# A change to a kernel

A Trainium2 kernel in Tile. Each change is traced through the code before it is run; then its result is given, and at the end why.

## The inputs

From the reference program:

~~~python
D_MODEL = 1024
BATCH = 1
SEQ = 256
DEPTH = 2
A_HEADS = 4
A_DK = 128
A_DV = 256
A_QK = A_HEADS * A_DK
A_V = A_HEADS * A_DV
GATE_SOFT_CAP = 15.0
B_HEADS = 8
B_DK = 128
B_DV = 128
B_WIDTH = B_HEADS * B_DK
CONV_K = 4
CHUNK = 64
D_FF = ((8 * D_MODEL // 3 + 255) // 256) * 256
DEEPNORM_ALPHA = (2.0 * DEPTH) ** 0.25
DEEPNORM_BETA = (8.0 * DEPTH) ** -0.25
LN_EPS = 1e-5
RMS_EPS = 1e-6
IN_SIZES = (A_QK, A_QK, A_V, A_V, A_HEADS, A_HEADS, 3 * B_WIDTH, B_WIDTH, B_HEADS, B_HEADS, D_MODEL, D_MODEL)
N_IN = sum(IN_SIZES)
SPLIT_POINTS = tuple(int(v) for v in np.cumsum(IN_SIZES)[:-1])
HEAD_DIM = 64
D_RNN = D_MODEL // 2
H_RNN = D_RNN // HEAD_DIM
RNN_BLOCK = D_RNN // H_RNN
CONV_W = 4
RG_C = 8.0
H_FOX = (D_MODEL // 2) // HEAD_DIM
FOX_W = H_FOX * HEAD_DIM
H_SB = D_MODEL // HEAD_DIM
SB_W = H_SB * HEAD_DIM
D_FF_2 = 11 * D_MODEL // 4
Q_BLOCK = 128
N_EVEN = (DEPTH + 1) // 2
N_ODD = DEPTH // 2
HY_IN = 2 * D_RNN + 3 * FOX_W + H_FOX
HY_MIX = D_RNN + FOX_W
def setup_inputs(seed=0):
    out = dict(first_inputs(seed))
    for name, value in second_inputs(seed + 1).items():
        if name != "x":
            out[name + "_2"] = value
    return out
def setup_inputs(seed=0):
    import zlib
    import numpy as np
    out = dict(_drawn_inputs(seed))
    spreads = {}
    factors = {'b_igate': 8.0,
     'g_mlstm_norm': 49.804,
     'g_gdn_norm': 8.0,
     'rg_conv_b_2': 3.22,
     'rg_gate_b_2': 23.084,
     'fox_qk_norm_2': 4.15}
    for name, (base, spread) in spreads.items():
        noise = np.random.default_rng([zlib.crc32(name.encode()), seed]).standard_normal(out[name].shape)
        drawn = base * np.exp(spread * noise) if base else spread * noise
        out[name] = jnp.asarray(drawn.astype(out[name].dtype))
    for name, factor in factors.items():
        out[name] = (out[name] * factor).astype(out[name].dtype)
    return out
~~~

## The kernel

This version passes the check below. Parts that the changes do not touch are left out, as marked.

~~~python
import math
from contextlib import ExitStack
import concourse.bass as bass
from concourse import mybir
from concourse.masks import make_identity
F32 = mybir.dt.float32
F32R = mybir.dt.float32r
BF16 = mybir.dt.bfloat16
AF = mybir.ActivationFunctionType
ALU = mybir.AluOpType
AX = mybir.AxisListType
PSUM = bass.MemoryType.PSUM
DRAM = bass.MemoryType.DRAM
P = 128
T = 256
D = 1024
KD = D // P
DFF = 2816
FFN_BLOCKS = [(512 * j, 512) for j in range(5)] + [(2560, 256)]
DEPTH = 2
# ... lines 21 to 24 left out
def bc(ap, axis, n):
    a = ap.unsqueeze(axis)
    shape = list(a.shape)
    shape[axis] = n
    return a.to_broadcast(shape)
class Task:
    def __init__(self, gen):
        self.gen, self.due, self.after, self.done = gen, 0.0, (), False
class XT:
    def __init__(self, hl):
        self.hl, self.ready = hl, [None, None]
class Net:
    RAW_BUFS = 4
    W_BUFS = 8
# ... lines 39 to 44 stand in the diff
        self.nc = nc = tc.nc
        self.n = 0
        self.clock, self.tasks, self.pumping = 0.0, [], False
        self.later, self.early = [], []
        self.cp = es.enter_context(tc.tile_pool(name="const", bufs=1))
        self.wp = es.enter_context(tc.tile_pool(name="weights", bufs=1))
        self.xp = es.enter_context(tc.tile_pool(name="xs", bufs=1))
        self.pp = es.enter_context(tc.tile_pool(name="psum", bufs=1, space=PSUM))
        self.dp = es.enter_context(tc.tile_pool(name="bounce", bufs=2, space=DRAM))
        self.x = []
        for m in range(2):
            t = self.cp.tile([P, D], F32, name=f"x{m}")
# ... lines 57 to 59 left out
    def spawn(self, gen):
        t = Task(gen)
        self.step(t)
        if not t.done:
            self.tasks.append(t)
        return t
# ... lines 66 to 92 left out
    def wait(self, *ts):
        ts = [t for t in ts if t is not None]
        while not all(t.done for t in ts):
            self.pump()
            if all(t.done for t in ts):
                break
            self.clock = min(t.due for t in self.tasks if not t.after)
    def mm(self, out, lhsT, rhs, start=True, stop=True):
        n = 1
        for d in rhs.shape[1:]:
            n *= d
        self.clock += n * (4 if rhs.dtype == F32 else 1) / 2400.0
        self.nc.tensor.matmul(out, lhsT, rhs, start=start, stop=stop)
    def tp(self, out, src, ident=None):
        self.clock += src.shape[0] * 2 / 2400.0
        self.nc.tensor.transpose(out, src, self.ident if ident is None else ident)
    def pool(self, name, side=None):
        return self.tc.tile_pool(name=name, bufs=1, side=side, reuse_waits="tile")
    def banks(self, **n):
        self.nbanks = dict(n, pg=3)
        self.ph = self.tc.tile_pool(name="banks", bufs=1, space=PSUM, reuse_waits="tile")
        return self.ph
# ... lines 115 to 117 left out
    def tile(self, pool, shape, tag, bufs=1, dt=F32, pad=None):
        return pool.tile(shape, dt, tag=tag, bufs=bufs, name=self.nm(tag), padded_shape=pad)
    def ps(self, shape, tag="acc"):
        pool = self.pp if tag == "pg" else self.bp
        return self.tile(pool, shape, tag, self.nbanks[tag], pad=[P, 512] if len(shape) == 2 else None)
    def consts(self):
        nc, cp = self.nc, self.cp
        self.ident = cp.tile([P, P], F32, name="ident")
        make_identity(nc, self.ident)
        self.identr = cp.tile([P, P], F32R, name="identr")
        nc.vector.tensor_copy(self.identr, self.ident)
# ... lines 129 to 136 stand in the diff
            for name, step, cm, base in masks:
                tmp = mp.tile([P, P], F32, name=name + "_t")
                r = cp.tile([P, P], F32R, name=name)
                nc.vector.memset(tmp, 0.0)
                nc.gpsimd.affine_select(tmp, tmp, [[step, P]], ALU.is_ge, NEG, base, cm)
                nc.vector.tensor_copy(r, tmp)
                setattr(self, name, r)
        blk = cp.tile([P, P // 16], F32, name="blk")
# ... lines 145 to 147 left out
        self.even, self.odd, self.nodd = (cp.tile([P, 1], F32, name=w) for w in ("even", "odd", "nodd"))
        nc.vector.tensor_reduce(self.even, blk[:, 0::2], axis=AX.X, op=ALU.add)
# ... lines 150 to 153 left out
        self.zero = cp.tile([P, 1], F32, name="zero")
# ... lines 155 to 172 left out
    def ahead(self, n=None):
        n = len(self.later) if n is None else n
        self.early += [self.wload(s) for s in self.later[:n]]
        self.later = self.later[n:]
# ... lines 177 to 189 left out
        self.mm(ps, a[1], b[0], start=start, stop=False)
        self.mm(ps, a[0], b[0], start=False, stop=False)
        self.mm(ps, a[0], b[1], start=False, stop=stop)
        self.pump()
    def tok(self, xT, wk, m):
        self.wait(xT.ready[m])
        n = wk[0][0].shape[1]
        ps = self.ps([P, n], "pg")
# ... lines 198 to 201 left out
    def feat(self, xT, wk, j):
        self.wait(*xT.ready)
        ps = self.ps([P, T], "pg")
        for k, w in enumerate(wk):
            ws = [t[:, j * P:(j + 1) * P] for t in w]
            self.mm3(ps, ws, [t[:, k] for t in xT.hl], k == 0, k == len(wk) - 1)
        return ps
    def feat2(self, xT, wk, j):
        self.wait(*xT.ready)
        ps = self.ps([P, 2, T], "pg")
# ... lines 212 to 216 left out
    def to_T(self, src, nblk, m, xT, kb, scale=None, delay=0.0, tag="tr"):
        yield delay
        for q in range(0, nblk, 4):
            nb = min(4, nblk - q)
# ... lines 221 to 225 left out
    def split(self, ps, out, scale=None):
# ... lines 227 to 234 left out
    def new_T(self, pool=None, tag="xT"):
        return XT([self.tile(pool or self.xp, [P, KD, T], tag + s, dt=F32R) for s in ("h", "l")])
    def rsqrt(self, out, v, scale=None, eps=None):
# ... lines 238 to 242 left out
        shape = list(out.shape)
# ... lines 244 to 246 left out
        nc.gpsimd.tensor_tensor(out, out, mh.to_broadcast(shape), op=ALU.pow)
# ... lines 248 to 267 left out
        xT = self.new_T()
# ... lines 269 to 283 left out
        xT = self.new_T()
# ... lines 285 to 287 left out
    def ffn(self, xT, w_up, w_down, finish, fp):
        nc = self.nc
        acc = [[self.ps([P, 512]) for n in range(2)] for m in range(2)]
        nb = len(FFN_BLOCKS)
        extra = (fp, self.FFN_EXTRA, 0)
        def down(j, m, st):
            hT, dw = st
            self.wait(hT.ready[m])
            kt = FFN_BLOCKS[j][1] // P
            for k in range(kt):
                hs = [t[:, k, m * P:(m + 1) * P] for t in hT.hl]
                for n in range(2):
                    self.mm3(acc[m][n], hs, dw[n][k], j == 0 and k == 0, j == nb - 1 and k == kt - 1)
# ... lines 301 to 307 stand in the diff
                    nc.scalar.activation(sg[:, :w], self.tok(xT, gw, m), AF.Silu)
                    nc.vector.tensor_tensor(sg[:, :w], sg[:, :w], self.tok(xT, uw, m), op=ALU.mult)
                    hT.ready[m] = self.spawn(self.to_T(sg, w // P, m, hT, 0, delay=1.5))
            else:
                for i in range(0, w // P, 2):
                    pg, pu = [self.feat2(xT, ws, i) for ws in (gw, uw)]
                    sg = self.tile(fp, [P, 2, T], "sg", 2)
# ... lines 315 to 326 stand in the diff
            finish(m, acc[m])
    def first_ffn(self, l, xT, rms):
        nc, a = self.nc, self.a
        with self.pool("ffn") as fp, self.banks(acc=4, tr=1) as self.bp:
# ... lines 331 to 333 left out
            def fin(m, acc):
                nonlocal nxt
                for n in range(2):
                    xs = self.x[m][:, n * 512:(n + 1) * 512]
                    nc.vector.scalar_tensor_tensor(xs, xs, ALPHA, acc[n], op0=ALU.mult, op1=ALU.add)
# ... lines 339 to 343 left out
    def first_mix(self, l, xT):
        nc, a = self.nc, self.a
        w_in = a["w_in"][l]
        with self.pool("mix") as mp, self.banks(acc=3, tr=2) as self.bp:
# ... lines 348 to 351 left out
            with self.pool("mlstm") as pm:
                va = self.mlstm_v(xT, w_in, pm)
                gt = self.gates(l, xT, w_in, mp, pa, pm)
# ... lines 355 to 359 left out
                self.wait(t_a)
            eb = ExitStack()
            pm = eb.enter_context(self.pool("branches"))
            haT = self.mlstm_out(l, xT, w_in, gt, num, mp, pm)
            self.wait(t_0)
# ... lines 365 to 370 left out
            self.wait(t_1)
            es.close()
            with self.pool("out", "right") as pb:
                yT, wo = self.branch_b(l, xT, w_in, hbT, y, mp, pb)
# ... lines 375 to 377 left out
    def gates(self, l, xT, w_in, mp, pa, pm):
        nc, a = self.nc, self.a
        V, S = nc.vector, nc.scalar
        mm = nc.tensor.matmul
        tl = self.tile
        bias = tl(mp, [P, 24], "bias24")
# ... lines 384 to 386 left out
        coef = tl(mp, [P, 12], "coef")
        V.memset(coef[:, 0:4], -1.0)
        nc.gpsimd.dma_start(out=coef[:, 4:12], in_=a["a_log"][l].partition_broadcast(P))
        S.activation(coef[:, 4:12], coef[:, 4:12], AF.Exp)
        V.tensor_scalar(coef[:, 4:12], coef[:, 4:12], -1.0, None, op0=ALU.mult)
        cwr = tl(pa, [96, P], "cv", 3, pad=[96, T])
        nc.gpsimd.dma_start(out=cwr, in_=a["conv_w"][l].rearrange("j (b p) -> (j b) p", p=P))
        pc = self.ps([P, 96], "tr")
        self.tp(pc, cwr, self.ident[:96, :96])
        cw = tl(mp, [P, 96], "cw")
        V.tensor_copy(cw, pc)
        wsm = self.wsmall([w_in[:, 3072:3080], w_in[:, 7176:7192]],
                          [tl(pa, [P, KD, 24], "cv", 3, pad=[P, KD, 32])] +
# ... lines 400 to 413 stand in the diff
    def few(self, xT, wk, pool, tag, bufs):
        n = wk[0][0].shape[1]
        self.wait(*xT.ready)
        ps = self.ps([n, T], "pg")
        for k, w in enumerate(wk):
            self.mm3(ps, w, [t[:, k] for t in xT.hl], k == 0, k == KD - 1)
        f = self.tile(pool, [n, T], tag, bufs, pad=[P, T])
        self.nc.vector.tensor_copy(f, ps)
        return f
    def few_rows(self, f):
        n = f.shape[0]
        pt = self.ps([P, 2, n], "tr")
        for m in range(2):
            self.tp(pt[:, m], f[:, m * P:(m + 1) * P], self.ident[:n, :n])
        return pt
    def gate_chain(self, pf, bias, sm, coef, t, mp, pm):
        nc = self.nc
        V, S, mm = nc.vector, nc.scalar, self.mm
        yield 1.0
        V.tensor_tensor(sm, self.few_rows(pf), bc(bias, 1, 2), op=ALU.add)
        cap, beta, sa, lg, cs = (t[k] for k in ("cap", "beta", "sa", "lg", "cs"))
        S.activation(cap, sm[:, :, 0:8], AF.Tanh, scale=1.0 / 15.0)
        V.tensor_scalar(cap, cap, 15.0, None, op0=ALU.mult)
        S.activation(beta, sm[:, :, 8:16], AF.Tanh, scale=0.5)
        V.tensor_scalar(beta, beta, 0.5, 0.5, op0=ALU.mult, op1=ALU.add)
        V.tensor_scalar(sa[:, :, 0:4], cap[:, :, 4:8], -1.0, None, op0=ALU.mult)
# ... lines 440 to 476 stand in the diff
        nc.vector.scalar_tensor_tensor(t, x, -1.0, x, op0=ALU.mult, op1=ALU.max)
        nc.scalar.activation(t, t, AF.Exp, scale=-1.0)
        nc.scalar.activation(t, t, AF.Ln, bias=1.0)
        nc.vector.scalar_tensor_tensor(out, x, 0.0, t, op0=ALU.max, op1=ALU.add)
    def conv2silu(self, out, ps, cw, blk, pool):
# ... lines 482 to 485 left out
        for s in (1, 2, 3):
            nc.vector.scalar_tensor_tensor(c[:, s:], ps[:, :T - s], w[3 - s], c[:, s:], op0=ALU.mult, op1=ALU.add)
        nc.scalar.activation(out, c, AF.Tanh, scale=0.5)
        nc.vector.scalar_tensor_tensor(out, out, 1.0, c, op0=ALU.add, op1=ALU.mult)
    def gdn_keys(self, hg, xT, w_in, gt, pa):
        tl = self.tile
# ... lines 492 to 496 left out
    def key_rows(self, g, i, ps, cw, blk, pa):
        S = self.nc.scalar
# ... lines 499 to 501 left out
        pt = self.ps([P, 2, P], "tr")
        for m in range(2):
            self.tp(pt[:, m], k2[:, m * P:(m + 1) * P])
        S.copy(g["ktok"][:, :, i], pt)
        junk = self.tile(pa, [P, P], "junk", 1, BF16)
        for m in range(2):
            S.activation(junk, pt[:, m], AF.Square, accum_out=g["ss"][:, m, i:i + 1])
    def gdn_inverse(self, hg, gt, g, ts, pa):
# ... lines 510 to 529 stand in the diff
        for m in range(2):
            V.tensor_tensor(ktok[:, m], ktok[:, m], bc(ss[:, m], 2, P), op=ALU.mult)
        yield 4.0
        for m in range(2):
            pt = self.ps([P, 4, P], "tr")
            for i in range(4):
                self.tp(pt[:, i], ktok[:, m, i])
            S.copy(knT[:, :, m * P:(m + 1) * P], pt)
            yield 0.7
        V.tensor_tensor(ktok[:, 0], ktok[:, 0], bc(kdec[:, h0:h0 + 4], 2, P), op=ALU.mult)
# ... lines 540 to 579 left out
    def gdn_vq(self, hg, xT, w_in, gt, g, pa):
        tl = self.tile
        h0 = hg * 4
# ... lines 583 to 590 left out
    def value_rows(self, g, i, ps, cw, blk, pa):
# ... lines 592 to 594 left out
        pt = self.ps([P, 2, P], "tr")
# ... lines 596 to 604 left out
        pq = self.ps([P, 2], "tr")
# ... lines 606 to 608 left out
    def doubling(self, g, m, pa):
        nc = self.nc
        V, S, tl, mm = nc.vector, nc.scalar, self.tile, self.mm
# ... lines 612 to 619 left out
        rows = [slice(32 * j, 32 * j + 32) for j in range(4)]
        yield 0.8
        py = self.ps([P, 4, 16])
# ... lines 623 to 637 left out
        py = self.ps([P, 4, 32])
# ... lines 639 to 662 left out
        py = self.ps([P, 4, 64])
# ... lines 664 to 674 left out
    def gdn_solve(self, hg, gt, g, og, pa):
        nc = self.nc
        V, S, tl, mm = nc.vector, nc.scalar, self.tile, self.mm
        h0 = hg * 4
        beta, eg, fo = (gt[k] for k in ("beta", "eg", "fo"))
# ... lines 680 to 682 left out
        ktok, knT, E, De, vt, qT, fq = (g[k] for k in ("ktok", "knT", "E", "De", "vt", "qT", "fq"))
        self.rsqrt(fq, fq, eps=4.0 * RMS_EPS)
        V.tensor_scalar(fq, fq, P ** -0.5, None, op0=ALU.mult)
        for m in range(2):
# ... lines 687 to 690 left out
            V.tensor_tensor(E[:, m], E[:, m], pa_, op=ALU.mult)
# ... lines 692 to 694 left out
        for m in range(2):
            b4 = bc(beta[:, m, h0:h0 + 4], 2, P)
            if m:
                e4 = bc(eg[:, h0:h0 + 4], 2, P)
                pk = self.ps([P, 4, P])
                for i in range(4):
                    mm(pk[:, i], knT[:, i, P:T], S0[:, i])
                tmp = tl(pa, [P, 4, P], "tmp")
                V.tensor_tensor(tmp, pk, e4, op=ALU.mult)
                V.tensor_tensor(vt[:, 1], vt[:, 1], tmp, op=ALU.subtract)
                yield (ts[1],), 2.4
            pz = self.ps([P, 4, P])
            for i in range(4):
                mm(pz[:, i], De[:, m * 4 + i], vt[:, m, i])
            vn = tl(pa, [P, 4, P], "vn")
            V.tensor_tensor(vn, pz, b4, op=ALU.mult)
            yield 1.6
            if m == 0:
                pS = self.ps([P, 4, P])
                for i in range(4):
                    mm(pS[:, i], ktok[:, 0, i], vn[:, i])
                S0 = tl(pa, [P, 4, P], "S0")
                S.copy(S0, pS)
            po = self.ps([P, 4, P])
# ... lines 719 to 735 left out
        V.tensor_tensor(so, so, fq, op=ALU.mult)
        V.tensor_tensor(so, so, fq, op=ALU.mult)
# ... lines 738 to 748 left out
    def mlstm_qk(self, xT, w_in, pm):
        qaT = self.tile(pm, [P, 4, T], "qaT")
        kaT = self.tile(pm, [P, 4, T], "kaT")
        for c0, dst, sc in ((0, qaT, P ** -0.5), (512, kaT, 1.0)):
            w = self.wload(w_in[:, c0:c0 + 512])
            for i in range(4):
                self.nc.scalar.mul(dst[:, i], self.feat(xT, w, i), sc)
        return qaT, kaT
# ... lines 757 to 776 stand in the diff
            V.tensor_tensor(W, W, pss, op=ALU.mult)
            yield 2.0
            for m in range(2):
                pn = self.ps([P, T + 1])
                mm(pn, W[:, m * P:(m + 1) * P], va[:, 0, h], start=True, stop=m == 0)
                if m:
                    mm(pn, W[:, T:], va[:, 1, h], start=False, stop=True)
# ... lines 784 to 789 left out
        V.tensor_tensor(fh, fh, enm, op=ALU.max)
        V.reciprocal(fh, fh)
        V.tensor_tensor(msq, msq, fh, op=ALU.mult)
        V.tensor_tensor(msq, msq, fh, op=ALU.mult)
        self.rsqrt(msq, msq, 1.0 / T, RMS_EPS)
        V.tensor_tensor(fh, fh, msq, op=ALU.mult)
        V.tensor_scalar(fh, fh, 0.5, None, op0=ALU.mult)
    def gate(self, xT, wg, m, mp):
        t = self.tile(mp, [P, 512], "ga", 6)
        self.nc.scalar.activation(t, self.tok(xT, wg, m), AF.Tanh, scale=0.5)
        return t
    def mlstm_out(self, l, xT, w_in, gt, num, mp, pm):
        nc, a = self.nc, self.a
        V, tl = nc.vector, self.tile
        fh = gt["fh"]
# ... lines 805 to 824 left out
        t = self.tile(mp, [P, 2, T], "ga", 6)
        self.nc.scalar.activation(t, self.feat2(xT, wg, i), AF.Tanh, scale=0.5)
# ... lines 827 to 836 left out
    def gdn_out(self, l, xT, w_in, gt, og, solved, mp, pm):
        nc, a = self.nc, self.a
        V, S, tl = nc.vector, nc.scalar, self.tile
        fo = gt["fo"]
        gg = self.bcast_row(pm, a["g_gdn_norm"][l], "gh", P)
        V.tensor_scalar(gg, gg, 0.5, None, op0=ALU.mult)
        hbT = self.new_T(pm, "haT")
        ts = []
        def rows(n, m, t3):
# ... lines 846 to 864 left out
    def branch_b(self, l, xT, w_in, hbT, y, mp, pb):
        nc, a = self.nc, self.a
        V = nc.vector
        yT = self.new_T(pb, "yT")
# ... lines 869 to 871 left out
        for j, t in enumerate(gs):
# ... lines 873 to 876 left out
            if j == 1:
                wo = self.wo_load(a["w_out"][l], pb, 4)
        return yT, wo
    def mix_out(self, l, yT, wo, pb):
        a, V = self.a, self.nc.vector
        g = self.bcast_row(pb, a["ln1_g"][l], "lng", D)
        b = self.bcast_row(pb, a["ln1_b"][l], "lnb", D)
        xT, fill = self.next_input(None, pb)
# ... lines 885 to 890 left out
        self.mixed(yT, [(k, None) for k in range(KD)], wo, fin, 2, 2)
        return xT
    def run(self, phases, xT=None):
        self.later = phases[0][1]
        self.ahead()
        xT = xT or self.x_T()
# ... lines 897 to 899 left out
    def ffn2(self, l, i, xT, rms, out=None):
# ... lines 901 to 914 left out
    def wo_load(self, w, fp, extra):
        return [self.wload(w[:, n * 512:(n + 1) * 512], (fp, extra, max(0, 8 - extra - 4 * n))) for n in range(2)]
    def mixed(self, yT, parts, wo, finish, late, first):
        self.ahead()
        ps = {}
        def run(m, n, ks):
            if (m, n) not in ps:
                ps[m, n] = self.ps([P, 512], "pg")
            for j in ks:
                k, task = parts[j]
                self.wait(task)
# ... lines 926 to 934 left out
    def mixed_add(self, yT, parts, wo, rms, fp):
        xT, fill = self.next_input(rms, fp)
        def fin(m, ps):
            for n in range(2):
                xs = self.x[m][:, n * 512:(n + 1) * 512]
                self.nc.vector.tensor_tensor(xs, xs, ps[n], op=ALU.add)
            fill(m, 2.0)
        self.mixed(yT, parts, wo, fin, self.LATE, 3)
        return xT
    def pv(self, Pm, v, h, fp):
        pt = self.ps([P, 3, P], "tr")
        for j in range(3):
            self.tp(pt[:, j], Pm[:, j * P:(j + 1) * P])
        PT = self.tile(fp, [P, 3, P], "PT", 2)
        self.nc.scalar.copy(PT, pt)
        yield 1.2
        po = self.ps([P, 2, 64], "tr")
        vs = [v[:, m, h * 64:(h + 1) * 64] for m in range(2)]
        self.mm(po[:, 0], PT[:, 0], vs[0])
        self.mm(po[:, 1], PT[:, 1], vs[0], start=True, stop=False)
        self.mm(po[:, 1], PT[:, 2], vs[1], start=False, stop=True)
        return po
    def scores(self, ps, qT, kT, c, add):
        r = slice(64 * c, 64 * c + 64)
        for m, o in ((0, 0), (1, P)):
            n = (m + 1) * P
            self.mm(ps[:, o:o + n], qT[r, m * P:(m + 1) * P], kT[r, :n], start=True, stop=False)
            add(ps[:, o:o + n], m)
    def lanes(self, n, heads):
        ts = []
        for i, g in enumerate(heads):
            ts.append(self.spawn(self.chain(ts[i - n] if i >= n else None, g)))
        return ts
    def chain(self, before, g):
        yield (before,), 0.0
        yield from g
    def hybrid(self, l, xT, rms):
        nc, a, tl = self.nc, self.a, self.tile
        V, S = nc.vector, nc.scalar
# ... lines 974 to 980 stand in the diff
                                                    (("r", F32), ("h", F32R), ("l", F32R))])
            qk = [tl(fp, [P, 4, T], f"qkT{j}") for j in range(2)]
            ts = []
            for m in range(2):
# ... lines 985 to 994 stand in the diff
                ps = self.feat(xT, w, i)
                S.activation(xc[:, i], ps, AF.Identity, scale=rc[:, 12 + i:13 + i], bias=rc[:, 16 + i:17 + i])
                for s in (1, 2, 3):
                    j = 3 - s
                    V.scalar_tensor_tensor(xc[:, i, s:], ps[:, :T - s], rc[:, 4 * j + i:4 * j + i + 1], xc[:, i, s:],
                                           op0=ALU.mult, op1=ALU.add)
                if i == 0:
                    self.wait(*ts)
                    has_v = Task(None)
# ... lines 1004 to 1011 stand in the diff
            has_v.done = True
# ... lines 1013 to 1022 stand in the diff
        for r0, nme, pat, n in ((0, "rg_conv_w_2", "j (b p) -> (j b) p", 16), (20, "rg_gate_b_2", "j (b p) -> (j b) p", 8)):
            nc.gpsimd.dma_start(out=rr[r0:r0 + n], in_=a[nme][0].rearrange(pat, p=P))
        for r0, nme in ((16, "rg_conv_b_2"), (28, "rg_lambda_2")):
            nc.gpsimd.dma_start(out=rr[r0:r0 + 4], in_=a[nme][0].rearrange("(b p) -> b p", p=P))
# ... lines 1027 to 1033 stand in the diff
        sp = tl(fp, [P, 4], "sp")
        nl = tl(fp, [P, 4], "nl")
        V.tensor_scalar(nl, rc[:, 28:32], -1.0, None, op0=ALU.mult)
        self.softplus(sp, nl, fp, [P, 4])
        V.tensor_scalar(c["sp4"], sp, 4.0, None, op0=ALU.mult)
        V.tensor_scalar(c["nsp4"], sp, -4.0, None, op0=ALU.mult)
        nc.gpsimd.memset(gw, 0.0)
        for g in range(2):
            for h in range(2):
                r = slice(64 * h, 64 * h + 64)
                src = a["rg_gate_w_2"][0, g].rearrange("(b c) i j -> c i b j", c=2)[h]
                nc.gpsimd.dma_start(out=gw[r, g, :, r], in_=src)
        for j in range(2):
            for h in range(2):
                nc.gpsimd.dma_start(out=qkg[64 * h:64 * h + 64, j:j + 1],
                                    in_=a["fox_qk_norm_2"][0, j].rearrange("(d o) -> d o", o=1))
        V.tensor_scalar(qkg[:, 0:1], qkg[:, 0:1], 0.125, None, op0=ALU.mult)
# ... lines 1051 to 1064 stand in the diff
        p3 = ps.rearrange("p (h c) -> p h c", c=64)
        nc.scalar.activation(sq, p3, AF.Square)
        st = tl(fp, [P, 8], "qst", 2)
        nc.vector.tensor_reduce(st, sq, axis=AX.X, op=ALU.add)
        self.rsqrt(st, st, 1.0 / 64, RMS_EPS)
        nc.vector.tensor_tensor(sq, p3, bc(st, 2, 64), op=ALU.mult)
        yield 4.0
        pt = self.ps([P, 4, P], "tr")
        sf = sq.rearrange("p h c -> p (h c)")
        for i in range(4):
            self.tp(pt[:, i], sf[:, i * P:(i + 1) * P])
        nc.scalar.mul(nT[:, :, m * P:(m + 1) * P], pt, g)
        yield 1.0
    def fox_head(self, h, qk, nl, v, has_v, yf, fp):
        nc, tl, mm = self.nc, self.tile, self.mm
# ... lines 1080 to 1089 stand in the diff
        sm = tl(fp, [P, 2], "smx", 3)
        Pm = tl(fp, [P, 384], "Pm", 3)
        for m, (o, n) in enumerate(((0, P), (P, T))):
            V.tensor_reduce(mx[:, m:m + 1], pz[:, o:o + n], axis=AX.X, op=ALU.max, negate=True)
        for m, (o, n) in enumerate(((0, P), (P, T))):
            S.activation(Pm[:, o:o + n], pz[:, o:o + n], AF.Exp, bias=mx[:, m:m + 1], accum_out=sm[:, m:m + 1])
        V.reciprocal(sm, sm)
        yield 2.6
        yield (has_v,), 0.0
        po = yield from self.pv(Pm, v, h, fp)
        V.tensor_tensor(yf[:, :, h * 64:(h + 1) * 64], po, bc(sm, 2, 64), op=ALU.mult)
    def pair_T(self, heads, ys, yT, kb):
        yield tuple(heads), 0.6
        pt = self.ps([P, 2, P], "tr")
        for m in range(2):
            self.tp(pt[:, m], ys[m])
        self.split(pt.rearrange("p m t -> p (m t)"), [t[:, kb] for t in yT.hl])
        yield 1.0
    def rglru(self, xc, c, fp):
        nc, tl, mm = self.nc, self.tile, self.mm
        V, S = nc.vector, nc.scalar
        aa = tl(fp, [P, 4, T], "aa")
        bb = tl(fp, [P, 4, T], "bb")
        gw, hb, sp4, nsp4 = (c[k] for k in ("gw", "hb", "sp4", "nsp4"))
        yield 2.0
        for i in range(4):
            tr = tl(fp, [P, T], "tr_", 2)
            ps = self.ps([P, 2, T], "tr")
            for g in range(2):
                mm(ps[:, g], gw[:, g, i], xc[:, i])
            S.activation(tr, ps[:, 0], AF.Tanh, scale=0.5, bias=hb[:, i:i + 1])
            ti = tl(fp, [P, T], "ti", 2)
            S.activation(ti, ps[:, 1], AF.Tanh, scale=0.5, bias=hb[:, 4 + i:5 + i])
            V.scalar_tensor_tensor(xc[:, i], ti, 1.0, xc[:, i], op0=ALU.add, op1=ALU.mult)
            S.activation(aa[:, i], tr, AF.Exp, scale=nsp4[:, i:i + 1], bias=nsp4[:, i:i + 1])
            S.activation(bb[:, i], tr, AF.Tanh, scale=sp4[:, i:i + 1], bias=sp4[:, i:i + 1])
            S.activation(tr, aa[:, i], AF.Square)
            V.scalar_tensor_tensor(bb[:, i], tr, 1.0, bb[:, i], op0=ALU.add, op1=ALU.mult)
            yield 2.0
        S.activation(bb, bb, AF.Sqrt, scale=0.25)
        yield 2.0
        for i in range(4):
            V.tensor_tensor(bb[:, i], bb[:, i], xc[:, i], op=ALU.mult)
            V.tensor_tensor_scan(xc[:, i], aa[:, i], bb[:, i], 0.0, op0=ALU.mult, op1=ALU.add)
            yield 1.0
    def lru_out(self, i, ps, lru, xc, ga, yT, fp):
        nc = self.nc
        V, S = nc.vector, nc.scalar
        g2 = self.tile(fp, [P, T], "g2", 2)
        S.activation(g2, ps, AF.Square)
        V.tensor_scalar(g2, g2, 0.044715, 1.0, op0=ALU.mult, op1=ALU.add)
        V.tensor_tensor(g2, g2, ps, op=ALU.mult)
        S.activation(g2, g2, AF.Tanh, scale=math.sqrt(2.0 / math.pi))
        V.scalar_tensor_tensor(ga[:, i], g2, 1.0, ps, op0=ALU.add, op1=ALU.mult)
        yield (lru,), 0.0
        V.scalar_tensor_tensor(ga[:, i], xc[:, i], 0.5, ga[:, i], op0=ALU.mult, op1=ALU.mult)
        self.split(ga[:, i], [t[:, i] for t in yT.hl])
        yield 1.0
    def stick(self, l, xT, rms):
        nc, a, tl = self.nc, self.a, self.tile
        V, S = nc.vector, nc.scalar
        w_in = a["sb_w_qkv_2"][0]
        with self.pool("stick") as fp, self.banks(z=2, tr=3) as self.bp:
            self.tc.keep_in_program_order(S.preload_act_table_set("natural_log_exp_and_others"))
            yT = self.new_T(fp, "yT")
            one = tl(fp, [P, T], "one")
            V.memset(one, 1.0)
            v = tl(fp, [P, 2, D], "v")
            wv, wq = [self.wfirst(w_in[:, c:c + 512]) for c in (2048, 0)]
            wk = self.wload(w_in[:, 1024:1536], (fp, self.SB_EXTRA, 0))
# ... lines 1160 to 1162 left out
            heads, parts = [], []
            for hc in range(2):
                for i in range(4):
                    pr = 4 * hc + i
                    if pr in self.SB_V:
                        m = self.SB_V.index(pr)
                        S.copy(v[:, m, 512:], self.tok(xT, wv, m))
                        if m:
                            wq2 = self.wload(w_in[:, 512:1024], (fp, self.SB_EXTRA, 2))
                    if pr == 4:
                        wq, wk = wq2, self.wload(w_in[:, 1536:2048])
                    qT = tl(fp, [P, T], "qT", 3)
                    kT = tl(fp, [P, T], "kT", 3)
                    S.mul(qT, self.feat(xT, wq, i), 0.125)
                    S.copy(kT, self.feat(xT, wk, i))
                    ys = tl(fp, [P, 2, 2, 64], "ys", 3)
                    for c in range(2):
                        before = heads[-3] if len(heads) > 2 else None
                        heads.append(self.spawn(self.chain(before, self.stick_head(2 * pr + c, qT, kT, v, ys, one, fp))))
                    parts.append((pr, self.spawn(self.pair_T(heads[-2:], [ys[:, m].rearrange("p c d -> p (c d)")
                                                                         for m in range(2)], yT, pr))))
            return self.mixed_add(yT, parts, self.wo_load(a["sb_w_out_2"][0], fp, self.SB_EXTRA), rms, fp)
    def stick_head(self, h, qT, kT, v, ys, one, fp):
        nc, tl, mm = self.nc, self.tile, self.mm
        V, S = nc.vector, nc.scalar
        yield 0.6
        pz = self.ps([P, 384], "z")
        def add(ps, m):
            mm(ps[:, m * P:], self.identr, self.neg_ls, start=False, stop=True)
        self.scores(pz, qT, kT, h % 2, add)
        t = tl(fp, [P, 384], "t", 3)
        S.activation(t, pz, AF.Abs)
        S.activation(t, t, AF.Exp, scale=-1.0)
        S.activation(t, t, AF.Ln, bias=1.0)
        V.scalar_tensor_tensor(t, pz, 0.0, t, op0=ALU.max, op1=ALU.add)
        R = tl(fp, [P, 384], "R", 3)
        for o, n in ((0, P), (P, T)):
            V.tensor_tensor_scan(R[:, o:o + n][:, ::-1], one[:, :n], t[:, o:o + n][:, ::-1], 0.0,
                                 op0=ALU.mult, op1=ALU.add)
        V.tensor_tensor(R, pz, R, op=ALU.subtract)
        S.activation(R, R, AF.Exp)
        yield 5.0
        po = yield from self.pv(R, v, h, fp)
        V.tensor_copy(ys[:, :, h % 2], po)
def program(net, a, out):
    up = lambda w: [w[:, :512], w[:, DFF:DFF + 512]]
    mix = lambda l: [a["w_in"][l][:, 1024 + 512 * n:1536 + 512 * n] for n in range(2)]
    phases = []
    for l in range(DEPTH):
        rms = a["ffn_norm_2"][0, 0] if l == DEPTH - 1 else None
        phases.append((lambda x, l=l: net.first_mix(l, x), mix(l)))
        phases.append((lambda x, l=l, rms=rms: net.first_ffn(l, x, rms), up(a["w_ffn_up"][l])))
    for l in range(DEPTH):
        w = [up(a["ffn_w_in_2"][l, i]) for i in range(2)]
        phases.append((lambda x, l=l: net.ffn2(l, 0, x, a["mix_norm_2"][l]), w[0]))
        if l % 2 == 0:
            hw = a["hy_w_in_2"][0]
            phases.append((lambda x, l=l: net.hybrid(l, x, a["ffn_norm_2"][l, 1]), [hw[:, 1024:1536], hw[:, 1536:2048]]))
# ... lines 1221 to 1236 left out
_OUTS = [((1, 256, 1024), "float32")]
def kernel(**inputs):
# ... lines 1239 to 1248 left out
    shape, dtype = _OUTS[0]
# ... lines 1250 to 1254 left out
~~~

## The check

Each version is built for the chip and then run in the instruction-level simulator with its race detector on. The run must end, and the outputs must be finite and agree with the reference within bounds. A version can fail by a data race, a semaphore race, a deadlock, NaN or inf, wrong values, a read of memory that it has not written, or a refusal by the build. The simulator fills memory that was never written with NaN and refuses most reads of bytes that still belong to an earlier tile. Tile gives a tile its slot at its first write; tiles of one tag take their slots in the order in which the code first writes them, while other ready work may be reordered; a deadlock over slots is found when the kernel is built.

## Change 1, to the kernel above

~~~diff
--- before.py
+++ after.py
@@ -39,6 +39,7 @@
     FFN_EXTRA = 6
     LATE = 1
     SB_EXTRA = 6
+    HY_EXTRA = 2
     SB_V = (1, 2)
     def __init__(self, tc, a, es):
         self.tc, self.a = tc, a
@@ -129,8 +130,8 @@
         self.triu = cp.tile([P, T], F32, name="triu")
         nc.vector.memset(self.triu, 1.0)
         nc.gpsimd.affine_select(self.triu, self.triu, [[1, T]], ALU.is_ge, 0.0, 0, -1)
-        self.triur = cp.tile([P, T], F32R, name="triur")
-        nc.vector.tensor_copy(self.triur, self.triu)
+        self.sel = cp.tile([44, 12], F32R, name="sel")
+        nc.vector.tensor_tensor(self.sel, self.ident[:44, 0:12], self.ident[:44, 32:44], op=ALU.add)
         self.ones = self.triu[:, P:T]
         masks = (("neg_u", 1, -1, 0), ("neg_l", -1, 1, 0), ("neg_ls", -1, 1, -1))
         with self.pool("masks") as mp:
@@ -301,7 +302,7 @@
         sts = []
         for j, (c0, w) in enumerate(FFN_BLOCKS):
             gw, uw = [self.wfirst(w_up[:, c:c + w]) for c in (c0, DFF + c0)]
-            hT = XT([self.tile(fp, [P, 4, T], "hT" + s, 2, F32R) for s in ("h", "l")])
+            hT = XT([self.tile(fp, [P, 4, T], "hT" + s, 3, F32R) for s in ("h", "l")])
             if j == 0:
                 for m in range(2):
                     sg = self.tile(fp, [P, 512], "sg", 2)
@@ -315,12 +316,16 @@
                     nc.scalar.activation(sg, pg, AF.Silu)
                     nc.vector.tensor_tensor(sg, sg, pu, op=ALU.mult)
                     self.split(sg, [t[:, i:i + 2] for t in hT.hl])
+            if j == nb - 1:
+                self.ahead(1)
             dw = [self.wload(w_down[c0:c0 + w, n * 512:(n + 1) * 512], extra) for n in range(2)]
             sts.append((hT, dw))
             if 0 < j < nb - 1:
-                for m in range(2):
-                    down(j - 1, m, sts[j - 1])
+                down(j - 1, 0, sts[j - 1])
+                if j < nb - 2:
+                    down(j - 1, 1, sts[j - 1])
         self.ahead()
+        down(nb - 3, 1, sts[nb - 3])
         for m in range(2):
             for j in (nb - 2, nb - 1):
                 down(j, m, sts[j])
@@ -400,14 +405,14 @@
                           [tl(pa, [P, KD, 24], "k2", 3, F32R, pad=[P, KD, 32]) for _ in range(2)])
         sm = tl(mp, [P, 2, 24], "sm")
         pf = self.few(xT, wsm, pa, "k2", 3)
-        t = {k: tl(mp, [P, 2, n], k) for k, n in (("cap", 8), ("beta", 8), ("sa", 12), ("lg", 12), ("cs", 20),
-                                                  ("av", 4), ("ngc", 8), ("enm", 4), ("fo", 8), ("fh", 4))}
-        for k in ("lgh", "lgl"):
-            t[k] = tl(mp, [P, 2, 12], k, dt=F32R)
+        t = {k: tl(mp, [P, 2, n], k) for k, n in (("cap", 8), ("beta", 8), ("sa", 12), ("lg", 12), ("cs", 24),
+                                                  ("ngc", 8), ("enm", 4), ("fo", 8), ("fh", 4))}
+        t["rw"] = tl(mp, [P, 2, 2, 32], "rw")
+        nc.gpsimd.memset(t["rw"], 0.0)
+        t["gc"] = tl(mp, [44, T], "gc", dt=F32R)
         for k in ("eg", "kdec"):
             t[k] = tl(mp, [P, 8], k)
-        for k in ("nMh", "nMl"):
-            t[k] = tl(pm, [4, T], k, dt=F32R)
+        t["nM"] = tl(pm, [44, T], "nM", dt=F32R)
         t["cw"] = cw
         t["task"] = self.spawn(self.gate_chain(pf, bias, sm, coef, t, mp, pm))
         return t
@@ -440,37 +445,40 @@
         V.tensor_copy(sa[:, :, 4:12], sm[:, :, 16:24])
         self.softplus(lg, sa, mp, [P, 2, 12])
         V.tensor_tensor(lg, lg, bc(coef, 1, 2), op=ALU.mult)
-        V.tensor_copy(t["lgh"], lg)
-        V.tensor_tensor(t["lgl"], lg, t["lgh"].bitcast(F32), op=ALU.subtract)
         yield 8.0
-        cps = self.ps([P, 2, 20])
-        for m in range(2):
-            mm(cps[:, m, 4:12], self.triu[:, :P], lg[:, m, 4:12])
-            mm(cps[:, m, 12:20], self.ones, lg[:, m, 4:12])
-            mm(cps[:, m, 0:4], self.triu[:, :P], lg[:, m, 0:4], start=True, stop=m == 0)
-        mm(cps[:, 1, 0:4], self.ones, lg[:, 0, 0:4], start=False, stop=True)
+        cps = self.ps([P, 2, 24])
+        mm(cps[:, :, :12], self.triu[:, :P], lg)
+        mm(cps[:, :, 12:], self.ones, lg)
         V.tensor_copy(cs, cps)
-        V.tensor_tensor(t["av"], cap[:, :, 0:4], cs[:, :, 0:4], op=ALU.subtract)
+        V.tensor_tensor(cs[:, 1, 0:4], cs[:, 1, 0:4], cs[:, 0, 12:16], op=ALU.add)
+        rw = t["rw"]
+        V.tensor_copy(rw[:, :, :, :8], bc(cs[:, :, 4:12], 2, 2))
+        V.tensor_tensor(rw[:, :, :, 8:12], bc(cap[:, :, 0:4], 2, 2), bc(cs[:, :, 0:4], 2, 2), op=ALU.subtract)
         V.tensor_scalar(t["ngc"], cs[:, :, 4:12], -1.0, None, op0=ALU.mult)
         S.activation(t["eg"], cs[:, 1, 4:12], AF.Exp)
-        V.tensor_tensor(t["kdec"], cs[:, 0, 12:20], t["ngc"][:, 0], op=ALU.add)
+        V.tensor_tensor(t["kdec"], cs[:, 0, 16:24], t["ngc"][:, 0], op=ALU.add)
         S.activation(t["kdec"], t["kdec"], AF.Exp)
         yield 2.0
-        pr = self.ps([4, T], "tr")
-        for m in range(2):
-            self.tp(pr[:, m * P:(m + 1) * P], t["av"][:, m])
-        ar = self.tile(mp, [4, T], "ga", 6, pad=[4, 512])
+        pr = self.ps([44, T], "tr")
+        for m in range(2):
+            self.tp(pr[:, m * P:(m + 1) * P], rw[:, m].rearrange("p r c -> p (r c)")[:, :44])
+        self.row_parts(t["gc"], pr)
+        ar = self.tile(mp, [44, T], "ga", 6, pad=[44, 512])
         V.tensor_copy(ar, pr)
-        V.tensor_tensor_scan(ar, ar, self.zero[:4].to_broadcast([4, T]), 0.0, op0=ALU.max, op1=ALU.max)
+        V.tensor_tensor_scan(ar, ar, self.zero[:44].to_broadcast([44, T]), 0.0, op0=ALU.max, op1=ALU.max)
         V.tensor_scalar(ar, ar, -1.0, None, op0=ALU.mult)
-        V.tensor_copy(t["nMh"], ar)
-        V.tensor_tensor(t["nMl"], ar, t["nMh"].bitcast(F32), op=ALU.subtract)
+        self.row_parts(t["nM"], ar)
         yield 3.0
-        pt = self.ps([P, 2, 4], "tr")
-        for m in range(2):
-            self.tp(pt[:, m], ar[:, m * P:(m + 1) * P], self.ident[:4, :4])
-        V.tensor_tensor(t["enm"], pt, cs[:, :, 0:4], op=ALU.subtract)
+        pt = self.ps([P, 2, 12], "tr")
+        for m in range(2):
+            self.tp(pt[:, m], ar[:12, m * P:(m + 1) * P], self.ident[:12, :12])
+        V.tensor_tensor(t["enm"], pt[:, :, 8:12], cs[:, :, 0:4], op=ALU.subtract)
         S.activation(t["enm"], t["enm"], AF.Exp)
+    def row_parts(self, out, rows):
+        n = rows.shape[0]
+        V = self.nc.vector
+        V.tensor_copy(out, rows)
+        V.tensor_tensor(out[32:n], rows[32:n], out[32:n].bitcast(F32), op=ALU.subtract)
     def softplus(self, out, x, pool, shape):
         nc = self.nc
         t = self.tile(pool, shape, "sp_t")
@@ -510,20 +518,21 @@
         nc = self.nc
         V, S, tl, mm = nc.vector, nc.scalar, self.tile, self.mm
         h0 = hg * 4
-        lgh, lgl, ngc, beta, kdec = (gt[k] for k in ("lgh", "lgl", "ngc", "beta", "kdec"))
+        gc, ngc, beta, kdec = (gt[k] for k in ("gc", "ngc", "beta", "kdec"))
         ktok, ss, knT = g["ktok"], g["ss"], g["knT"]
         E = g["E"] = tl(pa, [P, 2, 4, P], "E")
         U = g["U"] = tl(pa, [P, 2, 4, P], "U")
         yield (gt["task"],), 0.0
-        for m in range(2):
-            pe = self.ps([P, 4, P])
-            for i in range(4):
-                c = 4 + h0 + i
-                mm(pe[:, i], self.identr, self.neg_u, start=True, stop=False)
-                mm(pe[:, i], lgh[:, m, c:c + 1].to_broadcast([P, P]), self.triur[:, :P], start=False, stop=False)
-                mm(pe[:, i], lgl[:, m, c:c + 1].to_broadcast([P, P]), self.triur[:, :P], start=False, stop=True)
-            for i in range(4):
-                S.activation(E[:, m, i], pe[:, i], AF.Exp, bias=ngc[:, m, h0 + i:h0 + i + 1])
+        for j in range(2):
+            pe = self.ps([P, 2, 2, P])
+            for i in range(2):
+                c = h0 + 2 * j + i
+                mm(pe[:, i], self.sel[:, c:c + 1].to_broadcast([44, P]), gc, start=True, stop=False)
+                mm(pe[:, i], self.identr, bc(self.neg_u, 1, 2), start=False, stop=True)
+            for i in range(2):
+                for m in range(2):
+                    c = h0 + 2 * j + i
+                    S.activation(E[:, m, 2 * j + i], pe[:, i, m], AF.Exp, bias=ngc[:, m, c:c + 1])
             yield 0.5
         yield tuple(ts), 1.0
         self.rsqrt(ss, ss, eps=4.0 * RMS_EPS)
@@ -757,20 +766,19 @@
     def mlstm(self, va, qaT, kaT, gt, num, mp, pa):
         nc = self.nc
         V, S, tl, mm = nc.vector, nc.scalar, self.tile, self.mm
-        av, nMh, nMl, enm, fh = (gt[k] for k in ("av", "nMh", "nMl", "enm", "fh"))
+        rw, nM, enm, fh = (gt[k] for k in ("rw", "nM", "enm", "fh"))
         den = tl(mp, [P, 2, 4], "den")
         msq = tl(mp, [P, 2, 4], "msq")
         yield (gt["task"],), 0.5
         for h in range(4):
-            sel = self.identr[:4, h:h + 1].to_broadcast([4, P])
+            sel = self.sel[:, 8 + h:9 + h].to_broadcast([44, P])
             pw = self.ps([P, 384])
             for c, o, w in ((0, 0, T), (T, P, P)):
-                mm(pw[:, c:c + w], sel, nMh[:, o:o + w], start=True, stop=False)
-                mm(pw[:, c:c + w], sel, nMl[:, o:o + w], start=False, stop=False)
+                mm(pw[:, c:c + w], sel, nM[:, o:o + w], start=True, stop=False)
                 mm(pw[:, c:c + P], self.identr, self.neg_u, start=False, stop=True)
             W = tl(mp, [P, 384], "ga", 6, pad=[P, 512])
-            S.activation(W[:, :T], pw[:, :T], AF.Exp, bias=av[:, 0, h:h + 1])
-            S.activation(W[:, T:], pw[:, T:], AF.Exp, bias=av[:, 1, h:h + 1])
+            S.activation(W[:, :T], pw[:, :T], AF.Exp, bias=rw[:, 0, 0, 8 + h:9 + h])
+            S.activation(W[:, T:], pw[:, T:], AF.Exp, bias=rw[:, 1, 0, 8 + h:9 + h])
             pss = self.ps([P, 384])
             mm(pss[:, :T], kaT[:, h, :P], qaT[:, h])
             mm(pss[:, T:], kaT[:, h, P:], qaT[:, h, P:])
@@ -974,7 +982,10 @@
         w_in = a["hy_w_in_2"][0]
         with self.pool("hyb") as fp, self.banks(z=2, tr=3) as self.bp:
             yT = self.new_T(fp, "yT")
-            c = self.hy_consts(fp)
+            self.tc.keep_in_program_order(S.preload_act_table_set("natural_log_exp_and_others"))
+            lp = ExitStack()
+            rp = lp.enter_context(self.pool("lru", side="right"))
+            c = self.hy_consts(fp, rp)
             v = tl(fp, [P, 2, 512], "v")
             ws = [self.wfirst(w_in[:, c:c + 512]) for c in (1024, 1536)]
             wf = self.wsmall([w_in[:, 2560:2568]], [tl(fp, [P, KD, 8], "f" + s, dt=d) for s, d in
@@ -985,10 +996,10 @@
                 for j in range(2):
                     ts.append(self.spawn(self.qk_norm(self.tok(xT, ws[j], m), c["qkg"][:, j:j + 1], m, qk[j], fp)))
             pf = self.few(xT, wf, fp, "few", 1)
-            nl = [tl(fp, [P, 2, 8], "nl" + s, dt=F32R) for s in ("h", "l")]
+            nl = tl(fp, [40, T], "nlT", dt=F32R)
             ts.append(self.spawn(self.fox_gates(pf, c["fb"], nl, fp)))
             yf = tl(fp, [P, 2, 512], "yf")
-            xc = tl(fp, [P, 4, T], "xc")
+            xc = tl(rp, [P, 4, T], "xc")
             rc = c["rc"]
             w = self.wload(w_in[:, 0:512])
             for i in range(4):
@@ -1004,8 +1015,8 @@
                     hs = self.lanes(3, [self.fox_head(h, qk, nl, v, has_v, yf, fp) for h in range(8)])
             fox = [self.spawn(self.pair_T(hs[2 * i:2 * i + 2], [yf[:, m, i * P:(i + 1) * P] for m in range(2)], yT, 4 + i))
                    for i in range(4)]
-            ga = tl(fp, [P, 4, T], "ga")
-            lru = self.spawn(self.rglru(xc, c, fp))
+            ga = tl(rp, [P, 4, T], "ga")
+            lru = self.spawn(self.rglru(xc, c, rp))
             w = self.wload(w_in[:, 2048:2560])
             for m in range(2):
                 S.copy(v[:, m], self.tok(xT, w, m))
@@ -1013,10 +1024,13 @@
             w = self.wload(w_in[:, 512:1024])
             out = []
             for i in range(4):
-                out.append(self.spawn(self.lru_out(i, self.feat(xT, w, i), lru, xc, ga, yT, fp)))
+                out.append(self.spawn(self.lru_out(i, self.feat(xT, w, i), lru, xc, ga, yT, rp)))
+            self.wait(*out)
+            lp.close()
             parts = [(i, out[i]) for i in range(4)] + [(4 + i, fox[i]) for i in range(4)]
-            return self.mixed_add(yT, parts, self.wo_load(a["hy_w_out_2"][0], fp, 2), rms, fp)
-    def hy_consts(self, fp):
+            with self.pool("wo", side="right") as wp:
+                return self.mixed_add(yT, parts, self.wo_load(a["hy_w_out_2"][0], wp, self.HY_EXTRA), rms, fp)
+    def hy_consts(self, fp, rp):
         nc, a, tl = self.nc, self.a, self.tile
         V = nc.vector
         rr = tl(fp, [32, P], "rr")
@@ -1027,7 +1041,7 @@
         pc = self.ps([P, 32], "tr")
         self.tp(pc, rr, self.ident[:32, :32])
         c = dict(rc=tl(fp, [P, 32], "rc"), hb=tl(fp, [P, 8], "hb"), sp4=tl(fp, [P, 4], "sp4"), nsp4=tl(fp, [P, 4], "nsp4"),
-                 gw=tl(fp, [P, 2, 4, P], "gw"), qkg=tl(fp, [P, 2], "qkg"))
+                 gw=tl(rp, [P, 2, 4, P], "gw"), qkg=tl(fp, [P, 2], "qkg"))
         rc, gw, qkg = c["rc"], c["gw"], c["qkg"]
         V.tensor_copy(rc, pc)
         V.tensor_scalar(c["hb"], rc[:, 20:28], 0.5, None, op0=ALU.mult)
@@ -1051,14 +1065,22 @@
         c["fb"] = self.bcast_row(fp, a["fox_fgate_b_2"][0], "fb", 8)
         return c
     def fox_gates(self, pf, fb, nl, fp):
-        V = self.nc.vector
+        V, mm = self.nc.vector, self.mm
         nlf = self.tile(fp, [P, 2, 8], "nlf")
+        rw = self.tile(fp, [P, 2, 2, 32], "rw")
+        self.nc.gpsimd.memset(rw, 0.0)
         yield 1.0
         V.tensor_tensor(nlf, self.few_rows(pf), bc(fb, 1, 2), op=ALU.add)
         V.tensor_scalar(nlf, nlf, -1.0, None, op0=ALU.mult)
         self.softplus(nlf, nlf, fp, [P, 2, 8])
-        V.tensor_copy(nl[0], nlf)
-        V.tensor_tensor(nl[1], nlf, nl[0].bitcast(F32), op=ALU.subtract)
+        V.tensor_copy(rw[:, :, :, :8], bc(nlf, 2, 2))
+        yield 5.0
+        pr = self.ps([40, 2, P], "tr")
+        r0, r1 = (rw[:, m].rearrange("p r c -> p (r c)")[:, :40] for m in range(2))
+        mm(pr[:, 0], r0, self.triu[:, :P])
+        mm(pr[:, 1], r0, self.ones, start=True, stop=False)
+        mm(pr[:, 1], r1, self.triu[:, :P], start=False, stop=True)
+        self.row_parts(nl, pr.rearrange("p m t -> p (m t)"))
     def qk_norm(self, ps, g, m, nT, fp):
         nc, tl = self.nc, self.tile
         sq = tl(fp, [P, 8, 64], "sq", 2)
@@ -1080,10 +1102,7 @@
         V, S = nc.vector, nc.scalar
         pz = self.ps([P, 384], "z")
         def add(ps, m):
-            for t in nl:
-                mm(ps, t[:, 0, h:h + 1].to_broadcast([P, P]), self.triur[:, :(m + 1) * P], start=False, stop=False)
-                if m:
-                    mm(ps[:, P:], t[:, 1, h:h + 1].to_broadcast([P, P]), self.triur[:, :P], start=False, stop=False)
+            mm(ps, self.sel[:40, h:h + 1].to_broadcast([40, P]), nl[:, :(m + 1) * P], start=False, stop=False)
             mm(ps[:, m * P:], self.identr, self.neg_l, start=False, stop=True)
         self.scores(pz, qk[0][:, h // 2], qk[1][:, h // 2], h % 2, add)
         mx = tl(fp, [P, 2], "mx", 3)
~~~

### Trace

1. Hunks in order.
- H1: constant `HY_EXTRA = 2`.
- H2: `triur` removed; `sel` [44,12] F32R added in `cp`.
- H3: tags `hTh`, `hTl` go from 2 to 3 slots.
- H4: `ahead(1)` at j=5; `down(3,1)` moves behind the loop.
- H5: `cs` widens to 24; `av`, `lgh`, `lgl`, `nMh`, `nMl` give way to `rw` [P,2,2,32], `gc` [44,T], `nM` [44,T].
- H6: `cps` [P,2,24] from two matmuls; `pr` [44,T]; `ar` [44,T]; `pt` [P,2,12]; new `row_parts`.
- H7: `pe` becomes [P,2,2,P], loop over j.
- H8: mlstm reads `sel`, `nM`, `rw`.
- H9 to H13: table preload; right-side pool `lru` for `gw`, `xc`, `ga` and the rglru tiles, closed before pool `wo`; `nl` [40,T].
- H14: `fox_gates` builds `rw`, `pr` [40,2,P] on tag "tr".
- H15: `add` in `fox_head` uses one `sel` matmul.

2. H2. `ident[:44, 0:12] + ident[:44, 32:44]`: column c holds 1 at rows c and 32+c. Both inputs start at partition 0. A matmul with column c as stationary sums row c and row 32+c of the moving operand. The shown uses of `triur` all leave with H7 and H15; the lines left out cannot be searched.

3. `row_parts`. The copy puts the F32R-rounded rows in `out`; then `out[32:n]` becomes rows minus their rounding. Row c is the high part and row 32+c the low part, provided both source rows hold the same values. Do the two inputs start together? `rows[32:n]` and `out[32:n]` both start at partition 32, with 12 or 8 partitions. With `rows` in PSUM there is one PSUM input only.

4. H3, H4. nb=6. Order: j=1..3 run `down(j-1,0)` and `down(j-1,1)`; j=4 runs `down(3,0)` only; j=5 none; then `down(3,1)`, `down(4,0)`, `down(5,0)`, `down(4,1)`, `down(5,1)`. For `acc[1]` the order is 0,1,2,3,4,5, so start falls on j=0,k=0 and stop on j=5,k=1. Each `acc` tile has its own bank. `hT` of j=3 is live when j=5 writes its `hT`: three live tiles (3,4,5), three slots. `hT[3]` reuses the slot of `hT[0]`, freed at j=1.

5. H4, weight slots. Does holding `dw[3]` longer block a later load? At j=5 the live weights are `dw[3]`, `dw[4]`, `gw`, `uw`, the `ahead(1)` load, `dw[5]`, then the second `ahead()` load. `gw` and `uw` are free once j=5's `feat2` calls end. The readers of `dw[3]` depend only on `hT[3]` and `acc[1]`, so data forms no cycle, but PE program order puts no reader of the new loads before `down(3,1)` either. The body of `wload` and how `extra` maps to slots are left out, so slots cannot be counted. Growth of `hT`: 4×256×4 = 4 KiB per tag, 8 KiB per partition; the total cannot be formed.

6. H6, `cps`. Shape 48 floats, one bank. First matmul start=True writes columns :12 of each m; the second start=True clears bits, not data, and writes 12:24. Neither accumulates later. Columns 0:12 are chunk cumsums, 12:24 chunk totals. `cs[:,1,0:4] += cs[:,0,12:16]` adds chunk 0's total for the four mlstm columns, as the removed matmul did. Old totals 12:20 were for `lg` 4:12; new 16:24 is 12+4 to 12+12, and `kdec` reads 16:24. Indices agree.

7. `rw`. Memset to 0 in `gates`, then columns :8 and 8:12 written for both r. Flattened "(r c)": 0..11 are r=0, 12..31 zero, 32..43 are r=1. After the transpose, rows 0..7 hold GDN cumsums, 8..11 `av`, repeated at 32..43. All 44 rows of `pr` are written for both m, so zero-weight rows carry finite values. The scan on `ar` starts from 0 with max, rows independent, negated; rows 8..11 match the old `ar`. `pt[:, :, 8:12]` selects them for `enm`. The `ga` pad stays 512 floats.

8. H7. `pe[:, i]` is [P,2,P], 256 columns; the whole tile 512 floats, one bank. For i=0: start writes `gc[c, :]` over 256 columns, then `neg_u` broadcast twice accumulates. For i=1 the start clears the bank's bits; the Trainium skill, PSUM — Partial Sum Buffer, warns this breaks a group still open, but group 0 has already stopped, and its data stays. Old value: sum over k≤j of `lg[k,m,c]`, the chunk cumsum at column j; `gc[c, m*128+j]` is `cs[j,m,4+c]`, the same. hg=0: c=0..3; hg=1, j=1, i=1: c=7, bias `ngc[:, m, 7]`, `E[:, m, 3]`. All eight slices of `E` are written. `yield (gt["task"],)` puts these after `gc` is written. The output view [P,2,P] matches the moving [P,2,P] for the second matmul; the first has moving [44,256] onto the same contiguous 256 columns.

9. H8. h=0 uses column 8 (rows 8, 40), h=3 column 11 (rows 11, 43): `nM` high plus low. Bias `rw[:, m, 0, 8+h]` is fp32 `av`. `rw` and `gc` sit in `mp`, open through the whole mix; `nM` stays in `pm`.

10. H14, H15. `pr[:,0][c,j]` = cumsum of chunk 0; `pr[:,1]` = total of chunk 0 plus cumsum of chunk 1. Stationary `r0` [128,40] and `triu` are both F32. The start on `pr[:,1]` follows a closed group. Old m=1: `triur[:, :256]` gave cumsum then ones, plus chunk 1's cumsum on columns P:. Equal to `nl[:, :256]`; m=0 takes `nl[:, :128]`. h=7 sums rows 7 and 39, inside 40; rows 8..31 are zero. `fox_gates` is in `ts`, and `self.wait(*ts)` precedes `lanes`, so the added `yield 5.0` cannot put a read before the write. `pr` is written and read without a yield between, so its "tr" slot returns at once. The memset follows other GpSimd work on different tiles.

11. H9 to H13. Spawned readers of `rp` tiles: `rglru` and `lru_out`. `self.wait(*out)` ends all four `lru_out`, each of which yields on `lru` before finishing, so nothing traces into `rp` after `lp.close()`. Fox tasks use `fp` only. `wo` reuses those bytes under `reuse_waits="tile"`. Do pending tasks read `wo` weights after `wp` closes? `mixed` issues its matmuls inside the `with`; the deferred `fill` takes `fp`. In `wo_load` the third value is max(0, 8−2−4n) = 6, 2, unchanged. The preload only affects table loads on ScalarE.

12. Weighing. No fault follows from the printed lines. Open points are FFN space and weight slots (steps 4, 5), both build matters decided by lines left out. The riskiest new access is the `sel` matmul reading all 44 rows of `gc` and `nM`, where an unwritten row would be refused as a read of memory not written; `nc.gpsimd.memset(t["rw"], 0.0)` and the full `tensor_copy(out, rows)` close it. The forecast is a pass.

Verdict before the run: it passes the check (chance of passing: 77 in 100).

### Result

The version failed with a data race.

~~~text
PsumBankConflict: PSUM bank conflict (core 0): PE WRITE(z_2294_14413) and the earlier PE WRITE(z_2294_14413) both use PSUM bank 7, partitions 0-31, and nothing orders them: the earlier instruction is PE instruction #8967 and engine PE is only synchronized with PE instructions through #8950. PSUM collision: two Tensor Engine matmuls from different row tiles (stationary operands at SBUF partitions 0 and 64, tiling mode 64x128) write the same PSUM bank quadrant (partitions 0-127 and 0-127) without ordering. The PE array runs different row tiles of one tiling mode concurrently; on trn2 this is NRT error 1004 (PSUM_COLLISION) at 4 or more fp32 columns per matmul and silently wrong sums at 1-2 columns.
Prior Instruction I-14415 :  PE Matmult out=[dt.float32@z_2294_14413_set:[[512, 128], [1, 128]]] in=[dt.float32r@nlT_2267_14312_set:[[256, 40], [1, 128]], dt.float32r@sel_83_set+1:[[12, 40], [0, 128]]] start_tensor_calc=False stop_tensor_calc=False tile_size=(64, 128) tile_position=(0, 0) 
Current Instruction I-14417 :  PE Matmult out=[dt.float32@z_2294_14413_set+128:[[512, 128], [1, 256]]] in=[dt.float32@qkT1_2247_14124_set+65536:[[1024, 64], [1, 256]], dt.float32@qkT0_2246_14123_set+65664:[[1024, 64], [1, 128]]] start_tensor_calc=True stop_tensor_calc=False tile_size=(64, 128) tile_position=(64, 0) 
~~~

## Trying a fix

Steps 2 and 10 check the values of the `sel` matmul, but not its row tile. In `fox_head`, `add` now has a 40-partition stationary operand from partition 0, so PE uses tile size (64, 128) at (0, 0); this is prior I-14415, m=0. For an odd head `scores` reads `qT[r]` from partition 64: current I-14417, m=1, the same mode at (64, 0), into the same z bank. Tile leaves the two in queue order, and the full-height `identr` matmul between them supplies no ordering that the detector counts. The removed `t[:, 0, h:h + 1]` operands had 128 partitions, hence another mode. The repair tried here takes `add` out of the 64-row mode: 96 partitions do, with rows from 40 up finite in `nl` and zero in `sel`. `gdn_inverse` and `mlstm` use 44 rows, but no matmul from partition 64 writes their printed `pe` and `pw` tiles.

~~~diff
--- before.py
+++ after.py
@@ -131,6 +131,6 @@
         nc.vector.memset(self.triu, 1.0)
         nc.gpsimd.affine_select(self.triu, self.triu, [[1, T]], ALU.is_ge, 0.0, 0, -1)
-        self.sel = cp.tile([44, 12], F32R, name="sel")
-        nc.vector.tensor_tensor(self.sel, self.ident[:44, 0:12], self.ident[:44, 32:44], op=ALU.add)
+        self.sel = cp.tile([96, 12], F32R, name="sel")
+        nc.vector.tensor_tensor(self.sel, self.ident[:96, 0:12], self.ident[:96, 32:44], op=ALU.add)
         self.ones = self.triu[:, P:T]
         masks = (("neg_u", 1, -1, 0), ("neg_l", -1, 1, 0), ("neg_ls", -1, 1, -1))
@@ -476,5 +476,5 @@
         S.activation(t["enm"], t["enm"], AF.Exp)
     def row_parts(self, out, rows):
-        n = rows.shape[0]
+        n = min(rows.shape[0], 64)
         V = self.nc.vector
         V.tensor_copy(out, rows)
@@ -528,5 +528,5 @@
             for i in range(2):
                 c = h0 + 2 * j + i
-                mm(pe[:, i], self.sel[:, c:c + 1].to_broadcast([44, P]), gc, start=True, stop=False)
+                mm(pe[:, i], self.sel[:44, c:c + 1].to_broadcast([44, P]), gc, start=True, stop=False)
                 mm(pe[:, i], self.identr, bc(self.neg_u, 1, 2), start=False, stop=True)
             for i in range(2):
@@ -772,5 +772,5 @@
         yield (gt["task"],), 0.5
         for h in range(4):
-            sel = self.sel[:, 8 + h:9 + h].to_broadcast([44, P])
+            sel = self.sel[:44, 8 + h:9 + h].to_broadcast([44, P])
             pw = self.ps([P, 384])
             for c, o, w in ((0, 0, T), (T, P, P)):
@@ -997,5 +997,5 @@
                     ts.append(self.spawn(self.qk_norm(self.tok(xT, ws[j], m), c["qkg"][:, j:j + 1], m, qk[j], fp)))
             pf = self.few(xT, wf, fp, "few", 1)
-            nl = tl(fp, [40, T], "nlT", dt=F32R)
+            nl = tl(fp, [96, T], "nlT", dt=F32R)
             ts.append(self.spawn(self.fox_gates(pf, c["fb"], nl, fp)))
             yf = tl(fp, [P, 2, 512], "yf")
@@ -1068,5 +1068,5 @@
         V, mm = self.nc.vector, self.mm
         nlf = self.tile(fp, [P, 2, 8], "nlf")
-        rw = self.tile(fp, [P, 2, 2, 32], "rw")
+        rw = self.tile(fp, [P, 2, 3, 32], "rw")
         self.nc.gpsimd.memset(rw, 0.0)
         yield 1.0
@@ -1074,8 +1074,8 @@
         V.tensor_scalar(nlf, nlf, -1.0, None, op0=ALU.mult)
         self.softplus(nlf, nlf, fp, [P, 2, 8])
-        V.tensor_copy(rw[:, :, :, :8], bc(nlf, 2, 2))
+        V.tensor_copy(rw[:, :, :2, :8], bc(nlf, 2, 2))
         yield 5.0
-        pr = self.ps([40, 2, P], "tr")
-        r0, r1 = (rw[:, m].rearrange("p r c -> p (r c)")[:, :40] for m in range(2))
+        pr = self.ps([96, 2, P], "tr")
+        r0, r1 = (rw[:, m].rearrange("p r c -> p (r c)") for m in range(2))
         mm(pr[:, 0], r0, self.triu[:, :P])
         mm(pr[:, 1], r0, self.ones, start=True, stop=False)
@@ -1103,5 +1103,5 @@
         pz = self.ps([P, 384], "z")
         def add(ps, m):
-            mm(ps, self.sel[:40, h:h + 1].to_broadcast([40, P]), nl[:, :(m + 1) * P], start=False, stop=False)
+            mm(ps, self.sel[:, h:h + 1].to_broadcast([96, P]), nl[:, :(m + 1) * P], start=False, stop=False)
             mm(ps[:, m * P:], self.identr, self.neg_l, start=False, stop=True)
         self.scores(pz, qk[0][:, h // 2], qk[1][:, h // 2], h % 2, add)
~~~

With 96 rows the `sel` matmul leaves the 64-row mode, so an odd head's z bank sees only one 64-row tile, as before the change. Rows 40 to 95 of `nl` come from zeroed columns of `rw`, and rows 44 to 95 of `sel` are zero, so sums stay. `row_parts` subtracts at most 32 partitions from partition 32. New cost: 256 bytes per partition for `rw` in the hybrid pool. Space, or a fault hidden in the later phases, is the remaining risk. Chance of passing: 85 in 100.

The patched version passed the check.

The run confirms that 96 rows end the conflict and that the larger `rw` fits; the patched version was not run on a chip. The patch cures the fault: `sel` leaves the 64-row mode. It gives up 256 bytes per partition and nothing of the change. "zero in `sel`" is false for rows 40 to 43, which hold ones in columns 8 to 11; `fox_head` reads columns 0 to 7, zero there. The printed code shows no other place to mend.

## Why change 1 failed

The rule comes from the Trainium skill, PSUM — Partial Sum Buffer: different row tiles of one tiling mode must not write one bank × quadrant together. `scores` stood in the passing kernel, protected because the old `add` broadcast to `[P, P]` and used every row of the array.

A chip would likely be harmed, since in the code of an odd head a score matmul and its `sel` matmul are adjacent, in different row tiles, at least 128 columns wide and in one bank (not run); Tile may issue other ready work between them.

The trace in hindsight. Step 10 went wrong. It tested H15 for values ("Equal to `nl[:, :256]`"), indices ("h=7 sums rows 7 and 39, inside 40") and write before read. It never set the new matmul beside its TensorE neighbours in `scores`. It never asked whether queue order suffices for two matmuls from different row tiles into one bank, though the printed lines give both start partitions.

Step 12 is therefore false in "No fault follows from the printed lines", and it chose the wrong riskiest access. The 44-row matmuls of steps 8 and 9 share `pe` and `pw` only with 128-row `identr` matmuls, and the patched version keeps them at 44 rows and passes.

The values that steps 8 to 10 derive for the `sel` matmuls hold on recount. The open points on FFN space and weight slots were not faults, since the build was accepted.

To carry over. When a change shrinks a matmul's contraction to 64 rows or fewer, list the start partition of every matmul that writes the same PSUM bank, for each loop value including odd heads. Two row tiles of one tiling mode in one bank × quadrant are not made safe by TensorE queue order.
